# A change to a kernel

A Trainium2 kernel in Tile. Each change is traced through the code before it is run; then its result is given, and at the end why.

## The inputs

From the reference program:

~~~python
D_MODEL = 1024
BATCH = 1
SEQ = 2048
DEPTH = 1
CTX_LEN = 256
GRID_W = 64
HG_HEADS = 8
HG_HEAD_DIM = 128
HG_WIDTH = HG_HEADS * HG_HEAD_DIM
CONV_GROUPS = 8
CONV_WIDTH = 1024
CONV_K = 3
MIX_WIDTH = HG_WIDTH + CONV_WIDTH
HG_COLS = 5 * HG_WIDTH
CONV_COLS = 4 * CONV_WIDTH
IN_COLS = HG_COLS + CONV_COLS
CHUNK = 64
EPS = 1e-6
kernel_name = 'hymba_hgrn2_shortconv_prefix_dit'
_drawn_inputs = setup_inputs
def setup_inputs(seed: int = 0) -> dict:
    key = jax.random.key(seed)
    ks = jax.random.split(key, 13)
    f32 = jnp.float32
    x = jax.random.normal(ks[0], (BATCH, SEQ, D_MODEL), f32)
    c = jax.random.normal(ks[1], (BATCH, D_MODEL), f32)
    ctx = jax.random.normal(ks[2], (BATCH, CTX_LEN, D_MODEL), f32)
    c_ctx = jax.random.normal(ks[3], (D_MODEL,), f32)
    norm_w = 1.0 + 0.02 * jax.random.normal(ks[4], (DEPTH, D_MODEL), f32)
    w_ada = 0.5 * D_MODEL ** -0.5 * jax.random.normal(ks[5], (DEPTH, D_MODEL, 3 * D_MODEL), f32)
    b_ada = 0.02 * jax.random.normal(ks[6], (DEPTH, 3 * D_MODEL), f32)
    w_in = D_MODEL ** -0.5 * jax.random.normal(ks[7], (DEPTH, D_MODEL, IN_COLS), f32)
    hg_lb_logits = 0.1 * jax.random.normal(ks[8], (2, DEPTH + 1, HG_WIDTH), f32)
    hg_onorm_w = 1.0 + 0.02 * jax.random.normal(ks[9], (DEPTH, HG_HEAD_DIM), f32)
    conv_w = CONV_K ** -0.5 * jax.random.normal(ks[10], (DEPTH, CONV_K, CONV_WIDTH), f32)
    w_out = MIX_WIDTH ** -0.5 * jax.random.normal(ks[11], (DEPTH, MIX_WIDTH, D_MODEL), f32)
    final_norm_w = 1.0 + 0.02 * jax.random.normal(ks[12], (D_MODEL,), f32)
    return {'x': x, 'c': c, 'ctx': ctx, 'c_ctx': c_ctx, 'norm_w': norm_w, 'w_ada': w_ada,
            'b_ada': b_ada, 'w_in': w_in, 'hg_lb_logits': hg_lb_logits, 'hg_onorm_w': hg_onorm_w,
            'conv_w': conv_w, 'w_out': w_out, 'final_norm_w': final_norm_w}
def setup_inputs(seed=0):
    import zlib
    import numpy as np
    out = dict(_drawn_inputs(seed))
    spreads = {}
    factors = {'ctx': 64.0,
     'c_ctx': 64.0,
     'norm_w': 6.53,
     'b_ada': 2.905,
     'hg_lb_logits': 33.684,
     'hg_onorm_w': 64.0,
     'final_norm_w': 8.357}
    for name, (base, spread) in spreads.items():
        noise = np.random.default_rng([zlib.crc32(name.encode()), seed]).standard_normal(out[name].shape)
        drawn = base * np.exp(spread * noise) if base else spread * noise
        out[name] = __import__('jax').numpy.asarray(drawn.astype(out[name].dtype))
    for name, factor in factors.items():
        out[name] = (out[name] * factor).astype(out[name].dtype)
    return out
~~~

## The kernel

This version passes the check below. Parts that the changes do not touch are left out, as marked.

~~~python
from contextlib import ExitStack
import numpy as np
import concourse.bass as bass
import concourse.tile as tile
from concourse import mybir
# ... lines 6 to 11 stand in the diff
ALU = mybir.AluOpType
PSUM = bass.MemoryType.PSUM
DRAM = bass.MemoryType.DRAM
P = 128
D = 1024
KT = D // P
SEQ = 2048
CTX = 256
NT = SEQ + CTX
GW = 512
NG = SEQ // GW
NCH = GW // P
HEADS = 8
HG = HEADS * P
NLEV = 7
NSUB = 5
SB = 32
# ... lines 29 to 32 left out
def sub(t, off, dims):
    return bass.AP(t.tensor, t.offset + off, [list(t.ap[0])] + [list(d) for d in dims])
@with_exitstack
def hybrid_layer(ctx: ExitStack, tc, x, c, cx, c_ctx, norm_w, w_ada, b_ada, w_in, lbl, onorm_w, conv_w,
                 w_out, fnorm_w, masks, ident_d, sel_d, out):
    nc = tc.nc
    V, S, G, PE, SY = nc.vector, nc.scalar, nc.gpsimd, nc.tensor, nc.sync
    cp = ctx.enter_context(tc.tile_pool(name="cp", bufs=1))
    sp = ctx.enter_context(tc.tile_pool(name="sp", bufs=8))
    wp = ctx.enter_context(tc.tile_pool(name="wp", bufs=6))
    hp = ctx.enter_context(tc.tile_pool(name="hp", bufs=1))
    rp = ctx.enter_context(tc.tile_pool(name="rp", bufs=10))
    scg = tc.tile_pool(name="scp", bufs=2, side="right")
    scp = scg.__enter__()
    qpg = tc.tile_pool(name="qp", bufs=2)
    qp = qpg.__enter__()
    dp = ctx.enter_context(tc.tile_pool(name="dp", bufs=1, space=DRAM))
    pj = ctx.enter_context(tc.tile_pool(name="pj", bufs=2, space=PSUM))
    pa = ctx.enter_context(tc.tile_pool(name="pa", bufs=3, space=PSUM))
    px = ctx.enter_context(tc.tile_pool(name="px", bufs=3, space=PSUM))
    yT = [dp.tile([P, 2 * HEADS, GW], F32, name=f"yT{g}", tag=f"yT{g}") for g in range(NG)]
    def pj_t(nm):
        return pj.tile([P, 512], F32, tag="pj", name=nm)
    def pa_t(nm):
        return pa.tile([P, 512], F32, tag="pa", name=nm)
    def px_t(nm):
        return px.tile([P, 512], F32, tag="px", name=nm)
    def ring(nm):
        return rp.tile([P, GW], F32, tag="ring", name=nm)
    def q_tile(nm):
        return qp.tile([P, 2, GW], F32, tag="Q", name=nm, bufs=6)
    def f_tile(nm):
        return scp.tile([P, 2, GW], F32, tag="f", name=nm)
    def k_tile(nm):
        return scp.tile([P, 2, GW], F32, tag="K", name=nm)
    def flat(t):
        return t.rearrange("p a b -> p (a b)")
    h_hi = hp.tile([P, KT, NT], F16, name="h_hi")
    h_lo = hp.tile([P, KT, NT], F16, name="h_lo")
    junk = hp.tile([P, D], F16, name="junk")
    def rsqrt(ss, n, inv_n, nm):
        v = sp.tile([P, 16], F32, tag="rs_v", name=f"rsv_{nm}", bufs=2)[:, :n]
        y = sp.tile([P, 16], F32, tag="rs_y", name=f"rsy_{nm}", bufs=4)[:, :n]
        a = sp.tile([P, 16], F32, tag="rs_a", name=f"rsa_{nm}", bufs=2)[:, :n]
        V.tensor_scalar(v, ss, inv_n, EPS, ALU.mult, ALU.add)
        V.tensor_scalar(a.bitcast(I32), v.bitcast(I32), 1, None, ALU.logical_shift_right)
        V.tensor_scalar(y.bitcast(I32), a.bitcast(I32), -1.0, float(0x5F3759DF), ALU.mult, ALU.add)
        for _ in range(3):
            V.scalar_tensor_tensor(a, y, -0.5, y, ALU.mult, ALU.mult)
            V.tensor_tensor(a, a, v, ALU.mult)
            V.scalar_tensor_tensor(y, a, 1.5, y, ALU.add, ALU.mult)
# ... lines 84 to 90 stand in the diff
            st = sp.tile([P, 4], F32, tag="scale", name=f"sc_{nm}", bufs=12)
        sti = st.bitcast(I32)
        V.tensor_scalar(sti[:, 2:3], ps[:, :1].bitcast(I32), 24, None, ALU.logical_shift_right)
        V.tensor_scalar(sti[:, 0:1], sti[:, 2:3], -EXP_UNIT, (204.0 - room) * EXP_UNIT, ALU.mult, ALU.add)
        V.tensor_scalar(sti[:, 1:2], sti[:, 2:3], EXP_UNIT, (50.0 + room) * EXP_UNIT, ALU.mult, ALU.add)
        return st
    def split(st, src, hi, lo):
        S.activation(hi, src, AF.Copy, scale=st[:, 0:1])
        V.scalar_tensor_tensor(lo, src, st[:, 0:1], hi, ALU.mult, ALU.subtract)
    cc = cp.tile([P, KT, 2], F32, name="cc")
    SY.dma_start(cc[:, :, 0], c.rearrange("o (k p) -> p (o k)", p=P))
    S.dma_start(cc[:, :, 1], c_ctx.rearrange("(k p) -> p k", p=P))
    ident = cp.tile([P, P], F32, name="ident")
    nw = cp.tile([P, KT], F32, name="nw")
    bada = cp.tile([P, 2 * KT], F32, name="bada")
    ab = cp.tile([P, 2, 2, KT], F32, name="ab")
    ada = cp.tile([P, 4, 4, 2], F32, name="ada")
    sc32 = cp.tile([P, KT, 32], F32, name="sc32")
    hsc = {}
    def cond():
        sg2 = cp.tile([P, KT, 2], F32, name="sg2")
        V.memset(sc32, 0.0)
        S.activation(sg2, cc, AF.Sigmoid)
        V.tensor_tensor(sc32[:, :, 0:2], cc, sg2, ALU.mult)
    def modulate():
        pada = pa_t("pada")
        for k in range(KT):
            wa = [(f_tile if j == 0 else k_tile)(f"wa{k}{j}") for j in range(2)]
            for j in range(2):
                SY.dma_start(flat(wa[j]), w_ada[0, k * P:(k + 1) * P, j * D:(j + 1) * D])
            for j in range(4):
                PE.matmul(pada[32 * j:32 * j + 32, :], sc32[:, k, :], wa[j // 2][:, j % 2],
                          start=k == 0, stop=k == KT - 1)
        return pada
    def modulate_end(pada):
        ada_r = ring("ada_r")
        V.tensor_copy(ada_r, pada)
        ptr = pa_t("ada_t")
        for q in range(4):
            PE.transpose(ptr[:, q * P:(q + 1) * P], ada_r[:, q * P:(q + 1) * P], ident)
        V.tensor_tensor(ada, ptr.rearrange("p (q j m) -> p j q m", q=4, j=4)[:, :, :, 0:2],
                        sub(bada, 0, [[4, 4], [1, 4], [0, 2]]), ALU.add)
    def affine(m, room):
        adaf = ada.rearrange("p j q m -> p (j q) m")
        habs = cp.tile([P, 1], F32, name=f"habs{m}")
        V.scalar_tensor_tensor(ab[:, m, 0], adaf[:, KT:, m], 1.0, nw, ALU.add, ALU.mult)
        V.tensor_copy(ab[:, m, 1], adaf[:, :KT, m])
        V.tensor_reduce(habs, ab[:, m].rearrange("p a k -> p (a k)"), mybir.AxisListType.X, ALU.add,
                        apply_absolute_value=True)
        hsc[m] = pow2_scale(habs, f"h{m}", keep=True, room=room)
        V.tensor_scalar(ab[:, m], ab[:, m], hsc[m][:, 0:1], None, ALU.mult)
    def norm_group(tok0, ntile, src, row0, m, nm):
        n = ntile * P
        xs = []
        ssq = sp.tile([P, 16], F32, tag="ssq", name=f"ssq_{nm}", bufs=4)
        def load(i):
            mk = q_tile if m == 0 else (f_tile, k_tile)[i]
            xt = flat(mk(f"xt_{nm}{i}"))
            (SY if i % 2 == 0 else S).dma_start(xt, src[0, row0 + i * P: row0 + (i + 1) * P, :])
            xs.append(xt)
        def square(i):
            S.activation(junk, xs[i], AF.Square, accum_out=ssq[:, i:i + 1])
        def norm():
            rstd = rsqrt(ssq[:, :ntile], ntile, 1.0 / D, nm)
            for i in range(ntile):
                V.tensor_scalar(xs[i], xs[i], rstd[:, i:i + 1], None, ALU.mult)
        def turn(k):
            pt = pa_t(f"xT_{nm}{k}")
            for i in range(ntile):
                PE.transpose(pt[:, i * P:(i + 1) * P], xs[i][:, k * P:(k + 1) * P], ident)
            h32 = ring(f"h32_{nm}{k}")
            S.activation(h32[:, :n], pt[:, :n], AF.Identity, bias=ab[:, m, 1, k:k + 1], scale=ab[:, m, 0, k:k + 1])
            hh = h_hi[:, k, tok0:tok0 + n]
            if nm == "x0":
                V.tensor_copy(hh, h32[:, :n])
            else:
                G.tensor_scalar(hh, h32[:, :n], 1.0, 0.0, ALU.mult, ALU.add)
            V.tensor_tensor(h_lo[:, k, tok0:tok0 + n], h32[:, :n], hh, ALU.subtract)
        return ([lambda i=i: load(i) for i in range(ntile)], [lambda i=i: square(i) for i in range(ntile)] + [norm],
                [lambda k=k: turn(k) for k in range(KT)])
    class W:
        pass
    def load_w(col0, nm):
        w = W()
        stage = wp.tile([P, KT, P], F32, tag="stage", name=f"ws_{nm}", bufs=3)
# ... lines 176 to 186 stand in the diff
        for m in range(2):
            V.tensor_tensor(w.sx[:, m:m + 1], w.st[:, 1:2], hsc[m][:, 1:2], ALU.mult)
    Td = [dp.tile([P, 4, 2, KT // 2, GW], F16, name=f"Td{tp}", tag=f"Td{tp}") for tp in range(2)]
    HK = KT // 2
    def combine_steps(tp, k):
        n0 = slice(tp * 2 * GW, tp * 2 * GW + GW)
        n1 = slice(tp * 2 * GW + GW, (tp + 1) * 2 * GW)
        nm = f"{tp}{k}"
        t = {}
        def value(nm_, kk, sl):
            r = t[nm_]
            V.tensor_tensor(r, h_hi[:, kk, sl], h_lo[:, kk, sl], ALU.add)
            return r
        def store(op, src):
            pair = rp.tile([P, 2, GW], F16, tag="ring", name=f"tp{op}_{nm}")
            S.activation(pair[:, 0], src, AF.Copy)
# ... lines 203 to 208 stand in the diff
            t["a"], t["b"] = b[:, 0], b[:, 1]
            a_, b_ = value("a", k, n0), value("b", k, n1)
            V.tensor_tensor(a_, b_, a_, ALU.subtract)
            store(0, a_)
        def two():
            c = buf(1)
            t["c"], t["d"] = c[:, 0], c[:, 1]
            c_ = value("c", HK + k, n1)
            V.tensor_tensor(t["b"], c_, t["b"], ALU.subtract)
            store(2, t["b"])
        def three():
            V.tensor_tensor(t["c"], t["c"], t["a"], ALU.subtract)
            store(1, t["c"])
        def four():
            d_ = value("d", HK + k, n0)
            V.tensor_tensor(d_, d_, t["c"], ALU.subtract)
            store(3, d_)
        return [one, two, three, four]
    ext = W()
    def load_pair(col0, col1, nm):
        w = W()
        stage, rs = [], []
        for i, c0 in enumerate((col0, col1)):
            sg_ = wp.tile([P, KT, P], F32, tag="stage", name=f"ws_{nm}{i}", bufs=3)
            SY.dma_start(sg_, w_in[0, :, c0:c0 + P].rearrange("(k p) n -> p k n", p=P))
            r = sp.tile([P, 1], F32, tag="rowsum", name=f"rsum_{nm}{i}", bufs=4)
            S.activation(junk.rearrange("p (k n) -> p k n", k=KT), sg_, AF.Abs, accum_out=r)
# ... lines 236 to 263 stand in the diff
        for d_ in range(2):
            SY.dma_start(lg[:, d_], lbl[d_].rearrange("l (h p) -> p l h", p=P))
        SY.dma_start(onw, onorm_w.rearrange("o p -> p o"))
        SY.dma_start(cw, conv_w[0].rearrange("j (b p) -> p j b", p=P))
        mx = cp.tile([P, 2, HEADS], F32, name="mx")
        ex = cp.tile([P, 2, 2, HEADS], F32, name="ex")
        V.tensor_tensor(mx, lg[:, :, 0], lg[:, :, 1], ALU.max)
        for l_ in range(2):
            V.tensor_tensor(ex[:, :, l_], lg[:, :, l_], mx, ALU.subtract)
        S.activation(ex, ex, AF.Exp)
        V.tensor_tensor(mx, ex[:, :, 0], ex[:, :, 1], ALU.add)
        V.reciprocal(mx, mx)
        V.tensor_tensor(lb, ex[:, :, 0], mx, ALU.mult)
        V.tensor_scalar(lb1, lb, -1.0, 1.0, ALU.mult, ALU.add)
        m32 = ring("m32")
        SY.dma_start(m32[:, :NSUB * SB], masks)
        V.tensor_copy(sub(mask, 0, [[1, NSUB * SB]]), m32[:, :NSUB * SB])
# ... lines 281 to 284 left out
    mask = qp.tile([P, NSUB, SB], U8, name="mask", bufs=1)
    def mix(t, n, B, np_, off=0):
        return sub(t, off, [[2 * B, np_], [n + B, 2], [1, B]])
    def level_k(kf, cur, n, lev):
# ... lines 289 to 292 left out
        V.tensor_tensor(m, m, sub(cur, nb + 1, [[2, np_], [-(nb + 1), 2], [0, B]]), ALU.mult)
    def level_q(qf, cur, n, lev):
# ... lines 295 to 298 left out
        V.tensor_tensor(m, m, sub(cur, 1, [[2, np_], [nb - 1, 2], [0, B]]), ALU.mult)
    def level_tot(cur, tot, tot7, n, lev, off):
        nb = n >> lev
        dst = tot7 if lev == NLEV - 1 else tot[:, off:off + nb]
        dst = sub(dst, 0, [[1, nb]])
# ... lines 304 to 309 left out
    class Seg:
# ... lines 311 to 341 left out
        def start_levels(s):
            s.tot = ring(f"tot_{s.nm}") if s.small else scp.tile([P, 2 * GW], F32, tag="tot", name=f"tot_{s.nm}",
                                                                 bufs=1)
# ... lines 345 to 385 left out
        def level5(s):
            n = s.n
            s.pt = pa_t(f"A5_{s.nm}")
            for ch in range(NCH):
                for j in range(P // SB):
                    i = j % 2
                    o = ch * P + j * SB
                    c0 = ch * P + (j - i) * SB
# ... lines 394 to 396 left out
        def level6(s):
# ... lines 398 to 408 left out
            for j in range(P // SB):
                js = slice(j * SB, (j + 1) * SB)
# ... lines 411 to 433 left out
    def context_steps(h):
        s = h.ctx
        def states():
            h.S = []
            for i in range(2):
                pt = s.outer(i)
                st = new_state(f"s0_{s.nm}{i}")
                c0, c1 = order(i, 2)
# ... lines 442 to 449 left out
    def scan_steps(h, s):
# ... lines 451 to 464 left out
        def outp():
            po = px_t(f"o_{s.nm}")
# ... lines 467 to 479 left out
    def second_steps(h, j):
# ... lines 481 to 483 left out
        def states():
            if j == 0:
                h.ssq = sp.tile([P, 16], F32, tag="ssq", name=f"ossq{h.hd}", bufs=4)
# ... lines 487 to 495 left out
        def outp():
            po = px_t(f"o2_{s.nm}")
# ... lines 498 to 500 left out
            for ch in range(NCH):
                S.activation(junk[:, :P], s.o[:, ch * P:(ch + 1) * P], AF.Square,
                             accum_out=h.ssq[:, j * NCH + ch:j * NCH + ch + 1])
        return [states, outp]
    def head_rstd(h):
        h.rstd = rsqrt(h.ssq, 16, 1.0 / P, f"o{h.hd}")
# ... lines 507 to 509 left out
        S.activation(s.sg, ps, AF.Sigmoid, scale=w.sx[:, 0:1])
# ... lines 511 to 527 left out
    class Conv:
# ... lines 529 to 549 left out
        def gate(s, ps, w):
            s.sg = ring(f"csg_{s.nm}")
            S.activation(s.sg, ps, AF.Sigmoid, scale=w.sx[:, 0:1])
            V.scalar_tensor_tensor(s.sg, ps, w.sx[:, 0:1], s.sg, ALU.mult, ALU.mult)
        def finish(s):
            V.tensor_tensor(s.sg, s.sg, s.cv, ALU.mult)
            put_y(HEADS + s.b, s.g, s.sg)
        def g_in(s, ps, w):
            s.gate(ps, w)
            s.finish()
    class PairConv:
        def __init__(s, b, tp):
            s.b, s.tp = b, tp
            s.c = [Conv(b, 2 * tp), Conv(b, 2 * tp + 1)]
        def first(s, w):
            sx = w.sx[:, 0:1]
            held = {}
            def through(i, raw):
                c = s.c[i]
                b = s.b
                V.scalar_tensor_tensor(raw, raw, sx, c.cg, ALU.mult, ALU.mult)
                c.conv(raw)
            def c11(ps):
                s.c[0].c_in(ps, w)
            def c21(r):
                through(0, r)
            def c22(r):
                held["h"] = r
            def c12(r):
                S.activation(r, r, AF.Copy, scale=sx)
                s.c[1].cg = r
                through(1, held["h"])
            return c11, c12, c21, c22
        def second(s, w):
            sx = w.sx[:, 0:1]
            def c11(ps):
                s.c[0].b_in(ps, w)
            def c21(r):
                s.c[0].g_in(r, w)
            def c22(r):
                s.c[1].gate(r, w)
            def c12(r):
# ... lines 592 to 598 stand in the diff
        T = ext.T[tp]
        def right(name, hl, k):
            if name == "B11":
                return hs[hl][:, k, n0]
            if name == "B21":
                return hs[hl][:, HK + k, n0]
            if name == "B22":
                return hs[hl][:, HK + k, n1]
# ... lines 607 to 619 stand in the diff
            V.tensor_tensor(r, a, b, ALU.add)
            return r
        a = pj_t(f"sa_{nm}")
        prod(a, "A11", "B11")
        p1 = ring(f"p1_{nm}")
        S.activation(p1, a, AF.Copy)
        b = pa_t(f"sb_{nm}")
        prod(b, "S2", "T2")
        u2 = plus(p1, b, "u2")
        prod(a, "A12", "B21", start=False)
        c11(a)
        c_ = pa_t(f"sc_{nm}")
        prod(c_, "S3", "T3")
        u3 = plus(u2, c_, "u3")
        d = pj_t(f"sd_{nm}")
        prod(d, "S1", "T1")
        c22(plus(u3, d, "c22"))
        e = pa_t(f"se_{nm}")
        prod(e, "A22", "T4")
        V.tensor_tensor(u3, u3, e, ALU.add)
        c21(u3)
        prod(d, "S4", "B22", start=False)
        V.tensor_tensor(u2, u2, d, ALU.add)
        c12(u2)
    late = W()
    late.rs = cp.tile([P, 17], F32, name="wrs")
    ext.T = {}
    pools = []
    def open_pool(nm, bufs):
        g_ = tc.tile_pool(name=nm, bufs=bufs, side="right")
        pools.append(g_)
        return g_.__enter__()
    def load_T(tp, pool):
        ext.T[tp] = pool.tile([P, 3, 2, HK, GW], F16, name=f"T{tp}", bufs=1)
        n1 = slice(tp * 2 * GW + GW, (tp + 1) * 2 * GW)
        for hl, ht in ((0, h_hi), (1, h_lo)):
            SY.dma_start(ht[:, :HK, n1], Td[tp][:, 0, hl])
        for op in (1, 2, 3):
            SY.dma_start(ext.T[tp][:, op - 1], Td[tp][:, op])
    def close_scan():
        scg.__exit__(None, None, None)
        ext.wp2 = open_pool("wp2", 2)
        load_T(0, ext.wp2)
    def close_heads():
        qpg.__exit__(None, None, None)
        op = open_pool("op", 1)
        load_T(1, op)
# ... lines 667 to 680 stand in the diff
        return stage
    def wo_scan(k):
# ... lines 683 to 697 stand in the diff
            for i in range(2):
                SY.dma_start(wa[i], w_ada[0, (k + i) * P:(k + i + 1) * P, 2 * D:])
            for i in range(2):
                for j in range(2):
                    r = 64 * i + 32 * j
                    PE.matmul(pg[0][r:r + 32, :], sc32[:, k + i, :], wa[i][:, j * 512:(j + 1) * 512],
                              start=k == 0, stop=k == KT - 2)
        def end():
            sel = ring("sel")
            SY.dma_start(sel[:, :2 * P], sel_d)
            r = ring("gate_rows")
            V.tensor_copy(r, pg[0])
            for j in range(2):
                SY.dma_start(r[32 * j + 2:32 * j + 3], b_ada[:, 2 * D + j * 512: 2 * D + (j + 1) * 512])
            for j in range(2):
                pt = pa_t(f"gate{j}")
                PE.matmul(pt, sel[:, j * P:(j + 1) * P], r, start=True, stop=True)
                V.tensor_copy(late.gate[:, j * 512:(j + 1) * 512], pt)
        return [lambda k=k: part(k) for k in range(0, KT, 2)] + [end]
    windows = []
    heads = []
    def col(kind, hd):
        return kind * HG + hd * P
    for hd in range(HEADS):
        h = Head()
        h.hd, h.prim, h.segs = hd, hd % 2, []
        heads.append(h)
        h.ctx = Seg(hd, SEQ, CTX, 1, f"c{hd}")
        for i, g in enumerate(order(h.prim, NG)):
            s = Seg(hd, g * GW, GW, 0, f"{hd}_{g}")
            h.segs.append(s)
    def seg_units(h, s):
        u = [(col(ZB_, h.hd), s.tok0, s.n, lambda ps, w: s.gate_in(0, ps, w)),
             (col(ZF_, h.hd), s.tok0, s.n, lambda ps, w: s.gate_in(1, ps, w)),
             (col(V_, h.hd), s.tok0, s.n, s.value_in)]
        if not s.small:
            u.append((col(Q_, h.hd), s.tok0, s.n, s.query_in))
# ... lines 735 to 738 left out
    stretch = [("head", hd, i) for hd in range(HEADS) for i in range(NG)]
    stretch += [("conv", 0, g) for g in range(NG)]
    stretch += [("pair", b, tp) for b in range(1, 8) for tp in range(2)]
    for wi, (kind, a, i) in enumerate(stretch):
        units, chain, extra = [], [], []
# ... lines 744 to 752 left out
        elif kind == "pair":
            pc = PairConv(a, i)
            c0 = cv0 + a * P
            units.append((("pair", c0 + 2 * 1024, c0), i, None, pc.first))
            units.append((("pair", c0 + 1024, c0 + 3 * 1024), i, None, pc.second))
        else:
            cvx = Conv(a, i)
            for j, fn in ((2, cvx.c_in), (0, cvx.h_in), (1, cvx.b_in), (3, cvx.g_in)):
                units.append((cv0 + j * 1024 + a * P, i * GW, GW, fn))
        if wi > 0 and stretch[wi - 1][0] == "head":
            _, pa_h, pi = stretch[wi - 1]
            chain += scan_steps(heads[pa_h], heads[pa_h].segs[pi])
        if prev is not None:
            if i == 1:
                units.append(gate_unit(prev, 0))
                for j in range(NG):
                    extra += second_steps(prev, j)
                extra.append(lambda prev=prev: head_rstd(prev))
            elif i == 2:
                units += [gate_unit(prev, 1), gate_unit(prev, 2)]
                extra += y_steps(prev, 0)
            elif i == 3:
                units.append(gate_unit(prev, 3))
                extra += y_steps(prev, 1) + y_steps(prev, 2)
        tail = heads[-1]
        if kind == "conv":
            if i < 3:
                units += [gate_unit(tail, j) for j in ((0,), (1, 2), (3,))[i]]
            if i == 1:
                for j in range(NG):
                    extra += second_steps(tail, j)
                extra.append(lambda: head_rstd(tail))
            elif i >= 2:
                extra += y_steps(tail, 2 * i - 4) + y_steps(tail, 2 * i - 3)
        older = None
        if kind == "head" and i == 0 and a >= 2:
            older = heads[a - 2]
        if kind == "conv" and i == 0:
            older = heads[-2]
        if older is not None:
            extra += y_steps(older, 3)
        if kind == "head" and a == 0 and i < NG - 1:
# ... lines 795 to 822 stand in the diff
    for st in first[0]:
        st()
    cond()
    SY.dma_start(ident, ident_d)
    for st in first[1]:
        st()
    next_w()
    pada = modulate()
    SY.dma_start(bada, b_ada[0, : 2 * D].rearrange("(k p) -> p k", p=P))
    SY.dma_start(nw, norm_w.rearrange("o (k p) -> p (o k)", p=P))
    modulate_end(pada)
    affine(0, 7)
    next_w()
    for i, st in enumerate(first[2]):
        if i == 4:
            next_w()
        st()
    small_params()
    affine(1, 5)
    next_w()
    ctx_norm = norm_group(SEQ, 2, cx, 0, 1, "c")
    x1_norm = norm_group(GW, NCH, x, GW, 0, "x1")
    for st in ctx_norm[0] + x1_norm[0]:
        st()
    def merge_steps(a, b):
        out_, na, nb = [], len(a), len(b)
        ia = ib = 0
        while ia < na or ib < nb:
            if ib >= nb or (ia < na and ia * nb <= ib * na):
                out_.append(a[ia])
                ia += 1
            else:
                out_.append(b[ib])
                ib += 1
        return out_
    ui = 0
    free = 0
    for wi, (units, chain, extra) in enumerate(windows):
# ... lines 861 to 881 stand in the diff
                    hh = h_hi[:, k, tok0:tok0 + n]
                    PE.matmul(ps[:, :n], w.hi[:, k, :], hh, start=k == 0, stop=False)
                    PE.matmul(ps[:, :n], w.hi[:, k, :], h_lo[:, k, tok0:tok0 + n], start=False, stop=False)
                    PE.matmul(ps[:, :n], w.lo[:, k, :], hh, start=False, stop=k == KT - 1)
                    tick(2 if n == GW else 1)
                fn(ps, w)
            if last[wk] == ui:
# ... lines 889 to 895 stand in the diff
            pace[1] += 1
        if stretch[wi] == ("conv", 0, 1):
# ... lines 898 to 946 stand in the diff
        'conv_w', 'w_out', 'final_norm_w']
def _constants():
    p = np.arange(P)
    diff = (p[:, None] % SB) ^ np.arange(SB)[None, :]
    m = np.zeros((P, NSUB, SB), np.float32)
    for lev in range(NSUB):
        m[:, lev, :] = (diff >> lev) == 1
    sel = np.zeros((P, 2, P), np.float32)
    for j in range(2):
        sel[[32 * j, 64 + 32 * j, 32 * j + 2], j, :] = 1.0
    return {"level_masks": m.reshape(P, NSUB * SB), "identity": np.eye(P, dtype=np.float32),
            "selector": sel.reshape(P, 2 * P)}
def kernel(**inputs):
    import concourse.bacc as bacc
# ... lines 961 to 964 left out
    args = [nc.dram_tensor(n, a.shape, mybir.dt.from_np(a.dtype), kind="ExternalInput").ap()
            for n, a in arrays.items()]
    args.append(nc.dram_tensor("out_0", (1, SEQ, D), F32, kind="ExternalOutput").ap())
# ... lines 968 to 971 left out
~~~

## The check

Each version is built for the chip and then run in the instruction-level simulator with its race detector on. The run must end, and the outputs must be finite and agree with the reference within bounds. A version can fail by a data race, a semaphore race, a deadlock, NaN or inf, wrong values, a read of memory that it has not written, or a refusal by the build. The simulator fills memory that was never written with NaN and refuses most reads of bytes that still belong to an earlier tile. Tile gives a tile its slot at its first write; tiles of one tag take their slots in the order in which the code first writes them, while other ready work may be reordered; a deadlock over slots is found when the kernel is built.

## Change 1, to the kernel above

~~~diff
--- before.py
+++ after.py
@@ -6,6 +6,7 @@
 from concourse._compat import with_exitstack
 F32 = mybir.dt.float32
 F16 = mybir.dt.float16
+BF16 = mybir.dt.bfloat16
 I32 = mybir.dt.int32
 U8 = mybir.dt.uint8
 AF = mybir.ActivationFunctionType
@@ -84,7 +85,9 @@
         return y
     def pow2_scale(rs, nm, keep=False, room=0):
         ps = px_t(f"ss_{nm}")
-        PE.matmul(ps[:, :1], sub(rs, 0, [[0, P]]), rs, start=True, stop=True)
+        rb = sp.tile([P, 1], BF16, tag="rb", name=f"rb_{nm}", bufs=4)
+        V.tensor_copy(rb, rs)
+        PE.matmul(ps[:, :1], sub(rb, 0, [[0, P]]), rb, start=True, stop=True)
         if keep:
             st = cp.tile([P, 4], F32, name=f"sc_{nm}")
         else:
@@ -176,11 +179,12 @@
         SY.dma_start(stage, w_in[0, :, col0:col0 + P].rearrange("(k p) n -> p k n", p=P))
         rs = sp.tile([P, 1], F32, tag="rowsum", name=f"rsum_{nm}", bufs=4)
         S.activation(junk.rearrange("p (k n) -> p k n", k=KT), stage, AF.Abs, accum_out=rs)
-        st = pow2_scale(rs, nm)
-        w.hi = wp.tile([P, KT, P], F16, tag="whi", name=f"wh_{nm}")
-        w.lo = wp.tile([P, KT, P], F16, tag="wlo", name=f"wl_{nm}")
-        split(st, stage, w.hi, w.lo)
-        w.st = st
+        def rest():
+            w.st = pow2_scale(rs, nm)
+            w.hi = wp.tile([P, KT, P], F16, tag="whi", name=f"wh_{nm}")
+            w.lo = wp.tile([P, KT, P], F16, tag="wlo", name=f"wl_{nm}")
+            split(w.st, stage, w.hi, w.lo)
+        w.rest = rest
         return w
     def finish_w(w, nm):
         w.sx = sp.tile([P, 2], F32, tag="sx", name=f"sx_{nm}", bufs=10)
@@ -203,6 +207,7 @@
             V.tensor_tensor(pair[:, 1], src, pair[:, 0], ALU.subtract)
             SY.dma_start(Td[tp][:, op, :, k, :], pair)
         def buf(i):
+            flush()
             return wp.tile([P, 2, GW], F32, tag="stage", name=f"tb{i}_{nm}", bufs=3)
         def one():
             b = buf(0)
@@ -236,28 +241,31 @@
             stage.append(sg_)
             rs.append(r)
         V.tensor_tensor(rs[0], rs[0], rs[1], ALU.add)
-        st = pow2_scale(rs[0], nm)
-        ta = [wp.tile([P, KT, P], F16, tag=f"w{x_}", name=f"w{x_}a_{nm}") for x_ in ("hi", "lo")]
-        tb = [wp.tile([P, KT, P], F16, tag=f"w{x_}", name=f"w{x_}b_{nm}") for x_ in ("hi", "lo")]
-        te = [ext.wp2.tile([P, 3 * HK, P], F16, tag=f"e{x_}", name=f"e{x_}_{nm}") for x_ in ("hi", "lo")]
-        a11, a12 = stage[0][:, :HK], stage[0][:, HK:]
-        a21, a22 = stage[1][:, :HK], stage[1][:, HK:]
-        s1 = rp.tile([P, HK, P], F32, tag="ring", name=f"s1_{nm}")
-        split(st, stage[0], ta[0], ta[1])
-        G.tensor_tensor(s1, a21, a22, ALU.add)
-        split(st, a22, tb[0][:, :HK], tb[1][:, :HK])
-        G.tensor_tensor(a21, a11, a21, ALU.subtract)
-        split(st, s1, tb[0][:, HK:], tb[1][:, HK:])
-        G.tensor_tensor(a11, s1, a11, ALU.subtract)
-        split(st, a21, te[0][:, HK:2 * HK], te[1][:, HK:2 * HK])
-        G.tensor_tensor(a12, a12, a11, ALU.subtract)
-        split(st, a11, te[0][:, :HK], te[1][:, :HK])
-        split(st, a12, te[0][:, 2 * HK:], te[1][:, 2 * HK:])
-        w.ops = {}
-        for i, (tile_, o) in {"A11": (ta, 0), "A12": (ta, HK), "A22": (tb, 0), "S1": (tb, HK), "S2": (te, 0),
-                              "S3": (te, HK), "S4": (te, 2 * HK)}.items():
-            w.ops[i] = [x_[:, o:o + HK] for x_ in tile_]
-        w.st = st
+        def rest():
+            st = pow2_scale(rs[0], nm)
+            ta = [wp.tile([P, KT, P], F16, tag=f"w{x_}", name=f"w{x_}a_{nm}") for x_ in ("hi", "lo")]
+            tb = [wp.tile([P, KT, P], F16, tag=f"w{x_}", name=f"w{x_}b_{nm}") for x_ in ("hi", "lo")]
+            ee = ext.wp2.tile([P, 2, 3 * HK, P], F16, tag="e", name=f"e_{nm}")
+            te = [ee[:, 0], ee[:, 1]]
+            a11, a12 = stage[0][:, :HK], stage[0][:, HK:]
+            a21, a22 = stage[1][:, :HK], stage[1][:, HK:]
+            s1 = rp.tile([P, HK, P], F32, tag="ring", name=f"s1_{nm}")
+            split(st, stage[0], ta[0], ta[1])
+            G.tensor_tensor(s1, a21, a22, ALU.add)
+            split(st, a22, tb[0][:, :HK], tb[1][:, :HK])
+            G.tensor_tensor(a21, a11, a21, ALU.subtract)
+            split(st, s1, tb[0][:, HK:], tb[1][:, HK:])
+            G.tensor_tensor(a11, s1, a11, ALU.subtract)
+            split(st, a21, te[0][:, HK:2 * HK], te[1][:, HK:2 * HK])
+            G.tensor_tensor(a12, a12, a11, ALU.subtract)
+            split(st, a11, te[0][:, :HK], te[1][:, :HK])
+            split(st, a12, te[0][:, 2 * HK:], te[1][:, 2 * HK:])
+            w.ops = {}
+            for i, (tile_, o) in {"A11": (ta, 0), "A12": (ta, HK), "A22": (tb, 0), "S1": (tb, HK), "S2": (te, 0),
+                                  "S3": (te, HK), "S4": (te, 2 * HK)}.items():
+                w.ops[i] = [x_[:, o:o + HK] for x_ in tile_]
+            w.st = st
+        w.rest = rest
         return w
     def small_params():
         lg = cp.tile([P, 2, 2, HEADS], F32, name="lg")
@@ -592,7 +600,7 @@
                 s.c[1].b_in(r, w)
                 s.c[1].finish()
             return c11, c12, c21, c22
-    def seven(w, tp, nm, tick, c11, c12, c21, c22):
+    def conv_right(tp):
         n0 = slice(tp * 2 * GW, tp * 2 * GW + GW)
         n1 = slice(tp * 2 * GW + GW, (tp + 1) * 2 * GW)
         hs = (h_hi, h_lo)
@@ -607,13 +615,15 @@
             if name == "T1":
                 return hs[hl][:, k, n1]
             return T[:, ("T2", "T3", "T4").index(name), hl, k, :]
-        def prod(ps, left, name, start=True):
-            hi, lo = w.ops[left]
-            for k in range(HK):
+        return right
+    def seven(left, right, nk, nm, tick, c11, c12, c21, c22):
+        def prod(ps, lname, name, start=True):
+            hi, lo = left(lname)
+            for k in range(nk):
                 rh = right(name, 0, k)
                 PE.matmul(ps, hi[:, k], rh, start=start and k == 0, stop=False, skip_group_check=not start)
                 PE.matmul(ps, hi[:, k], right(name, 1, k), start=False, stop=False, skip_group_check=not start)
-                PE.matmul(ps, lo[:, k], rh, start=False, stop=k == HK - 1, skip_group_check=not start)
+                PE.matmul(ps, lo[:, k], rh, start=False, stop=k == nk - 1, skip_group_check=not start)
                 tick()
         def plus(a, b, nm_):
             r = ring(f"{nm_}_{nm}")
@@ -667,14 +677,14 @@
         late.gate = op.tile([P, D], F32, name="gate_b")
         late.fw = op.tile([P, D], F32, name="fw")
         SY.dma_start(late.fw, bass.AP(fnorm_w.tensor, fnorm_w.offset, [[0, P], [1, D]]))
-    def wo(hl, k, lo_, n):
-        ht = (h_hi, h_lo)[hl]
-        if k < KT:
-            return ht[:, k, lo_:lo_ + n]
-        if k < 14:
-            return sub(ext.T[0], ((k - KT) * 2 + hl) * D + lo_, [[1, n]])
-        o = SEQ + ((k - 14) * 4 + lo_ // CTX) * NT
-        return sub(ht, o, [[NT, n // CTX], [1, CTX]])
+    deferred = []
+    def settle(w):
+        if w.rest is not None:
+            rest, w.rest = w.rest, None
+            rest()
+    def flush():
+        while deferred:
+            settle(deferred.pop(0)[1])
     def wo_stage(k, nm):
         stage = wp.tile([P, D], F32, tag="stage", name=f"wos_{nm}{k}", bufs=3)
         SY.dma_start(stage, w_out[0, k * P:(k + 1) * P, :])
@@ -683,15 +693,44 @@
         S.activation(junk, wo_stage(k, "a"), AF.Abs, accum_out=late.rs[:, k:k + 1])
     def wo_scale():
         V.tensor_reduce(late.rs[:, 16:17], late.rs[:, :16], mybir.AxisListType.X, ALU.max)
-        late.sc = pow2_scale(late.rs[:, 16:17], "wo", keep=True)
-    def wo_split(k):
-        st = wo_stage(k, "b")
-        if k >= 14:
-            st = st.rearrange("p (a b) -> p a b", b=CTX)
-        split(late.sc, st, wo(0, k, 0, D), wo(1, k, 0, D))
+        late.sc = pow2_scale(late.rs[:, 16:17], "wo", keep=True, room=1)
+    OPS = ("B11", "T2", "B21", "T3", "T1", "T4", "B22")
+    Wd = {o: dp.tile([P, 2, KT, GW], F16, name=f"Wd{o}", tag=f"Wd{o}") for o in OPS}
+    def wo_step(k):
+        def store(op, src):
+            pair = rp.tile([P, 2, GW], F16, tag="ring", name=f"wp{op}_{k}")
+            split(late.sc, src, pair[:, 0], pair[:, 1])
+            SY.dma_start(Wd[op][:, :, k, :], pair)
+        flush()
+        a, b = wo_stage(k, "b"), wo_stage(k + KT, "b")
+        b11, b12, b21, b22 = a[:, :GW], a[:, GW:], b[:, :GW], b[:, GW:]
+        t1 = ring(f"wt1_{k}")
+        V.tensor_tensor(t1, b12, b11, ALU.subtract)
+        store("B11", b11)
+        store("T1", t1)
+        V.tensor_tensor(b11, b22, t1, ALU.subtract)
+        store("B22", b22)
+        V.tensor_tensor(b22, b22, b12, ALU.subtract)
+        store("T2", b11)
+        store("T3", b22)
+        store("B21", b21)
+        V.tensor_tensor(b21, b21, b11, ALU.subtract)
+        store("T4", b21)
+    def wo_at(name, hl, k):
+        i = {"B11": 0, "T2": 1, "T1": 2, "T4": 3}.get(name)
+        if i is not None:
+            return (h_hi, h_lo)[hl][:, k, i * GW:(i + 1) * GW]
+        tile_, row = {"B21": (ext.T[0], hl * KT), "B22": (ext.T[1], hl * KT), "T3": (ext.T[hl], 2 * KT)}[name]
+        return sub(tile_, (row + k) * GW, [[1, GW]])
+    def load_wo(name, hls=(0, 1)):
+        for hl in hls:
+            first_ = wo_at(name, hl, 0)
+            step = wo_at(name, hl, 1).offset - first_.offset
+            SY.dma_start(sub(first_, 0, [[step, KT], [1, GW]]), Wd[name][:, hl])
     def gate_steps():
         pg = []
         def part(k):
+            flush()
             if k == 0:
                 pg.append(pa_t("gate_r"))
             wa = [wp.tile([P, D], F32, tag="stage", name=f"wg{k + i}", bufs=3) for i in range(2)]
@@ -795,28 +834,34 @@
             extra += sum(norm_group((i + 1) * GW, NCH, x, (i + 1) * GW, 0, f"x{i + 1}"), []) if i else []
         if kind == "head" and a >= 2 and i % 2 == 0 and a < 6:
             extra += combine_steps((a - 2) // 2, (a % 2) * 2 + i // 2)
+        if kind == "head" and a >= 6:
+            n = (a - 6) * NG + i
+            extra += [lambda k=k: wo_scan(k) for k in (2 * n, 2 * n + 1)]
         if kind == "pair":
             n = (a - 1) * 2 + i
-            if n < 8:
-                extra += [lambda k=k: wo_scan(k) for k in (2 * n, 2 * n + 1)]
-            elif n == 9:
-                extra += [wo_scale] + gate_steps()
-            elif n == 12:
-                extra += [lambda k=k: wo_split(k) for k in (14, 15)]
-            elif n == 13:
-                extra += [lambda k=k: wo_split(k) for k in range(14)]
+            if n == 0:
+                extra.append(wo_scale)
+            elif n < 9:
+                extra.append(lambda k=n - 1: wo_step(k))
+            elif n == 10:
+                extra += gate_steps()
         windows.append((units, chain, extra))
     uses = [u[0] for units, _, _ in windows for u in units]
     last = {wk: i for i, wk in enumerate(uses)}
     todo = list(dict.fromkeys(uses))
     ws = {}
-    def next_w():
+    def next_w(wait=0):
         if todo:
+            flush()
             wk = todo.pop(0)
             if isinstance(wk, tuple):
                 ws[wk] = load_pair(wk[1], wk[2], f"p{wk[1] // P}")
             else:
                 ws[wk] = load_w(wk, f"{wk // P}")
+            if wait:
+                deferred.append([wait, ws[wk]])
+            else:
+                settle(ws[wk])
     def need(wk):
         return 2 if isinstance(wk, tuple) else 1
     first = norm_group(0, NCH, x, 0, 0, "x0")
@@ -861,21 +906,26 @@
         if wi == 0:
             extra = ctx_norm[1] + ctx_norm[2] + x1_norm[1] + x1_norm[2]
         elif wi == 1:
-            extra = [next_w] + extra + [next_w]
+            extra = [lambda: next_w(12)] + extra + [lambda: next_w(12)]
         steps = merge_steps(chain, extra)
         total = sum(2 * 7 * HK if u[2] is None else KT * (2 if u[2] == GW else 1) for u in units)
         pace = [0, 0]
         def tick(weight=2):
             pace[0] += weight
+            for d_ in deferred:
+                d_[0] -= 1
+            while deferred and deferred[0][0] <= 0:
+                settle(deferred.pop(0)[1])
             while pace[1] < len(steps) and pace[1] * total < pace[0] * len(steps):
                 steps[pace[1]]()
                 pace[1] += 1
         for wk, tok0, n, fn in units:
             w = ws[wk]
+            settle(w)
             if not hasattr(w, "sx"):
                 finish_w(w, f"w{ui}")
             if n is None:
-                seven(w, tok0, f"{ui}", tick, *fn(w))
+                seven(w.ops.get, conv_right(tok0), HK, f"{ui}", tick, *fn(w))
             else:
                 ps = pj_t(f"u{ui}")
                 for k in range(KT):
@@ -889,7 +939,7 @@
                 free += need(wk)
                 while todo and need(todo[0]) <= free and (not isinstance(todo[0], tuple) or hasattr(ext, "wp2")):
                     free -= need(todo[0])
-                    next_w()
+                    next_w(12)
             ui += 1
         while pace[1] < len(steps):
             steps[pace[1]]()
@@ -898,49 +948,103 @@
             close_scan()
         elif stretch[wi] == ("conv", 0, 3):
             close_heads()
+        elif stretch[wi] == ("pair", 7, 0):
+            for o in OPS[:3]:
+                load_wo(o)
+            load_wo("T3", (0,))
     ysc, osc = {}, {}
     def y_scale(g):
         ym = cp.tile([P, 1], F32, name=f"ym{g}")
         V.tensor_reduce(ym, ymax[:, :, g], mybir.AxisListType.X, ALU.max)
-        ysc[g] = pow2_scale(ym, f"y{g}", keep=True)
+        ysc[g] = pow2_scale(ym, f"y{g}", keep=True, room=2)
         osc[g] = cp.tile([P, 1], F32, name=f"osc{g}")
         V.tensor_tensor(osc[g], ysc[g][:, 1:2], late.sc[:, 1:2], ALU.mult)
-    for t in range(SEQ // P):
-        g = t // NCH
-        if t % NCH == 0:
-            y_scale(g)
-        xt = ring(f"fx{t}a"), ring(f"fx{t}b")
-        for j in range(2):
-            SY.dma_start(xt[j], x[0, t * P:(t + 1) * P, j * 512:(j + 1) * 512])
-        yh, yl = [], []
-        for j in range(2):
-            ys = wp.tile([P, 8, P], F32, tag="stage", name=f"ys{t}{j}", bufs=3)
-            SY.dma_start(ys, yT[g][:, j * 8:(j + 1) * 8, (t % NCH) * P:(t % NCH + 1) * P])
-            hi = wp.tile([P, 8, P], F16, tag="whi", name=f"yh{t}{j}")
-            lo = wp.tile([P, 8, P], F16, tag="wlo", name=f"yl{t}{j}")
-            split(ysc[g], ys, hi, lo)
-            yh.append(hi)
-            yl.append(lo)
-        ssq = sp.tile([P, 16], F32, tag="ssq", name=f"fssq{t}", bufs=4)
-        for j in range(2):
+    load_wo("T3", (1,))
+    for o in OPS[4:]:
+        load_wo(o)
+    def out_prep(t):
+        g = t // 2
+        nm = f"o{t}"
+        A, ops = {}, {}
+        opsd[t] = ops
+        def load():
+            if t % 2 == 0:
+                y_scale(g)
+            o0 = (t % 2) * 2 * P
+            for i in ("11", "12", "21", "22"):
+                if i == "22":
+                    A[i] = ext.wp2.tile([P, KT, P], F32, tag="e", name=f"y{i}_{nm}")
+                else:
+                    A[i] = wp.tile([P, KT, P], F32, tag="stage", name=f"y{i}_{nm}", bufs=3)
+            for i in ("11", "21", "22", "12"):
+                c0, r0 = (int(i[1]) - 1) * KT, o0 + (int(i[0]) - 1) * P
+                SY.dma_start(A[i], yT[g][:, c0:c0 + KT, r0:r0 + P])
+        def put(name, src):
+            hi = wp.tile([P, KT, P], F16, tag="whi", name=f"h{name}_{nm}")
+            lo = wp.tile([P, KT, P], F16, tag="wlo", name=f"l{name}_{nm}")
+            split(ysc[g], src, hi, lo)
+            ops[name] = (hi, lo)
+        def sums():
+            s1 = A["s1"] = ext.wp2.tile([P, KT, P], F32, tag="e", name=f"s1_{nm}")
+            V.tensor_tensor(s1, A["21"], A["22"], ALU.add)
+            V.tensor_tensor(A["21"], A["11"], A["21"], ALU.subtract)
+            V.tensor_tensor(A["11"], s1, A["11"], ALU.subtract)
+            put("S2", A["11"])
+        def s4():
+            V.tensor_tensor(A["12"], A["12"], A["11"], ALU.subtract)
+            put("S4", A["12"])
+        return [load, lambda: put("A11", A["11"]), sums, lambda: put("A12", A["12"]), lambda: put("S3", A["21"]),
+                lambda: put("S1", A["s1"]), lambda: put("A22", A["22"]), s4]
+    def out_pair(t, tick):
+        g = t // 2
+        nm = f"o{t}"
+        ops = opsd[t]
+        xt, ssq = [], []
+        for m in range(2):
+            r0 = (2 * t + m) * P
+            xt.append([ring(f"x{m}{j}_{nm}") for j in range(2)])
+            for j in range(2):
+                SY.dma_start(xt[m][j], x[0, r0:r0 + P, j * 512:(j + 1) * 512])
+            ssq.append(sp.tile([P, 16], F32, tag="ssq", name=f"fssq{m}_{nm}", bufs=4))
+        def add(m, j, src, r):
             js = slice(j * 512, (j + 1) * 512)
-            pso = pa_t(f"po{t}{j}")
-            for k in range(16):
-                a, b_ = yh[k // 8][:, k % 8], yl[k // 8][:, k % 8]
-                wh = wo(0, k, j * 512, 512)
-                PE.matmul(pso, a, wh, start=k == 0, stop=False)
-                PE.matmul(pso, a, wo(1, k, j * 512, 512), start=False, stop=False)
-                PE.matmul(pso, b_, wh, start=False, stop=k == 15)
-            r = ring(f"fr{t}{j}")
-            V.scalar_tensor_tensor(r, pso, osc[g], late.gate[:, js], ALU.mult, ALU.mult)
-            V.tensor_tensor(xt[j], xt[j], r, ALU.add)
-            S.activation(junk[:, :512], xt[j], AF.Square, accum_out=ssq[:, j:j + 1])
-        V.tensor_tensor(ssq[:, 2:3], ssq[:, 0:1], ssq[:, 1:2], ALU.add)
-        rstd = rsqrt(ssq[:, 2:3], 1, 1.0 / D, f"f{t}")
-        for j in range(2):
-            js = slice(j * 512, (j + 1) * 512)
-            V.scalar_tensor_tensor(xt[j], xt[j], rstd, late.fw[:, js], ALU.mult, ALU.mult)
-            (SY if j else S).dma_start(out[0, t * P:(t + 1) * P, js], xt[j])
+            V.scalar_tensor_tensor(r, src, osc[g], late.gate[:, js], ALU.mult, ALU.mult)
+            V.tensor_tensor(xt[m][j], xt[m][j], r, ALU.add)
+            S.activation(junk[:, :512], xt[m][j], AF.Square, accum_out=ssq[m][:, j:j + 1])
+        def end(m):
+            V.tensor_tensor(ssq[m][:, 2:3], ssq[m][:, 0:1], ssq[m][:, 1:2], ALU.add)
+            rstd = rsqrt(ssq[m][:, 2:3], 1, 1.0 / D, f"f{m}_{nm}")
+            for j in range(2):
+                js = slice(j * 512, (j + 1) * 512)
+                V.scalar_tensor_tensor(xt[m][j], xt[m][j], rstd, late.fw[:, js], ALU.mult, ALU.mult)
+                r0 = (2 * t + m) * P
+                (SY if j else S).dma_start(out[0, r0:r0 + P, js], xt[m][j])
+        def c12(r):
+            add(0, 1, r, r)
+            end(0)
+        def c21(r):
+            add(1, 0, r, r)
+            end(1)
+        seven(ops.get, wo_at, KT, nm, tick, lambda ps: add(0, 0, ps, ring(f"r_{nm}")), c12, c21,
+              lambda r: add(1, 1, r, r))
+    NP_ = SEQ // P // 2
+    opsd = {}
+    prep = [out_prep(t) for t in range(NP_)]
+    steps = sum(([(p_[0], p_[1])] + [(f_,) for f_ in p_[2:]] for p_ in prep), [])
+    done = [0, 0]
+    def put_next():
+        if done[0] < len(steps):
+            for f_ in steps[done[0]]:
+                f_()
+            done[0] += 1
+    def out_tick():
+        done[1] += 1
+        if done[1] % KT == 0:
+            put_next()
+    for _ in range(6):
+        put_next()
+    for t in range(NP_):
+        out_pair(t, out_tick)
     for g_ in reversed(pools):
         g_.__exit__(None, None, None)
 _INS = ['x', 'c', 'ctx', 'c_ctx', 'norm_w', 'w_ada', 'b_ada', 'w_in', 'hg_lb_logits', 'hg_onorm_w',
~~~

### Trace

1. The diff, hunk by hunk.
 - `BF16` is added. `pow2_scale` copies `rs` into `rb` (sp, tag "rb", 4 slots) and runs its matmul on that.
 - `load_w` moves scale, whi/wlo and split into `rest()`. `buf` flushes before a "stage" tile.
 - `load_pair` gets a `rest()`, and tags "ehi"/"elo" become one tag "e" in `ext.wp2`.
 - `seven` takes `left`, `right` and `nk`, and `conv_right` is split off.
 - `wo`/`wo_split` go. `deferred`, `settle`, `flush`, seven `Wd` DRAM tiles, `wo_step`, `wo_at` and `load_wo` come.
 - `wo_scan` moves to heads 6 and 7. `wo_step` goes to pair windows n = 1..8, gates to n = 10.
 - `next_w(12)` delays `rest` by 12 ticks.
 - The output loop becomes seven-product passes with `out_prep`/`out_pair`. `load_wo` overwrites h and T.

2. `rb`: is the bf16 matmul legal, and does the rounding hurt? Both operands are bf16 in SBUF and PSUM is fp32. Only `logical_shift_right` by 24 of the sum is used, so rounding matters only next to a boundary. `V.tensor_copy(rb, rs)` writes the tile before it is read. Legal.

3. Range: y operands may now be sums of up to four terms (S4 = A12 − A21 − A22 + A11). `room=2` lowers the scale by four, so the old bound on a single y covers the sum. Weights use `room=1`, T4 has four terms, and w_out entries are about 0.02, with a scale near 2^7. No overflow.

4. Algebra. `wo_step` gives T1 = b12−b11, T2 = b22−T1 (in b11), T3 = b22−b12 and T4 = b21−T2, the same signs as `combine_steps`. `out_prep` gives S1 = a21+a22, S3 = a11−a21, S2 = S1−a11 and S4 = a12−S2. Each operand is put before its storage is overwritten. The values agree.

5. Output slots. Six `put_next` calls fill the 6 whi slots (A11, S2, A12, S3, S1, A22). After the 8 ticks of the A11 product, S4 is put into A11's slot, whose reads are already in the code. t = 1's load follows the S2 product, after `s4`, so stage is released. The lag of six holds through the last pass.

6. `load_wo` after ("pair",7,0) writes h columns 0:1024 and T[0]. Window (7,1) reads columns 1024:2048 and T[1]. T has 24 rows of GW: 0–15 for B21 or B22, 16–23 for T3. Disjoint.

7. Deferred loads: can a stage tile be wanted while `rest` is still ahead in the code? `next_w`, `buf`, `wo_step` and `part` all flush. `wo_scan` does not, but in heads 6 and 7 at most one stage slot of three is held by a deferred `load_w`, so the other two circulate. That closes the code order of `rest`. It does not show that a `rest` already issued can finish.

8. Which pairs are loaded when? whi has 6 slots and a pair needs 2. In the conv windows four conv weights and the tail's gate weight are live, so free = 1. The gate's last use is in conv 2, making free = 2, and `wp2` exists since conv 1, so the pair for `first` of b=1 (call it f1) loads. In conv 3, after the units for c and h, `second` of b=1 (s1) loads. After b and g, `first` of b=2 (f2) loads. Three pairs are now ahead of window (1,0).

9. Tag "e": `ext.wp2 = open_pool("wp2", 2)` gives 2 slots. f1 holds one, s1 the other. f2's `ee` needs f1's release. f1 is used in (1,0) and again in (1,1), its last reader being `prod(d, "S4", "B22", start=False)` near the end of the first unit of (1,1), since S4 lies in `te`.

10. What does f2 hold until then? Its `rest` runs at tick 12 in (1,0). `split(st, a21, te[0]...)`, `split(st, a11, te...)` and `split(st, a12, te...)` cannot run without the "e" slot. stage[1] holds a21 and stage[0] holds a11 and a12, so two of the three stage slots stay taken. In the old version `wo_scan` in those windows needed just one stage slot at a time, and the third slot served it.

11. Window (1,1) is n = 1, so `extra` is one `wo_step(0)` and `chain` is empty. `tick` at the first k of A11·B11 has pace[0] = 2, and 0·56 < 2·1 holds, so `wo_step(0)` is issued there, before p1 of the same `seven`. Its `flush()` changes nothing, since f2's `rest` is already issued.

12. `a, b = wo_stage(k, "b"), wo_stage(k + KT, "b")` needs two stage slots. `a` gets the third. `b` waits for a stage slot held by f2. `t1`, the B11 pair and the T1 pair depend only on `a`, so they go ahead. `V.tensor_tensor(b11, b22, t1, ...)` and `store("B22", b22)` need `b`, so the B22 pair, tag "ring", cannot have its first write.

13. Could the `seven` go on meanwhile? `p1 = ring(...)` has tag "ring" and is written later in the code than the B22 pair. Tiles of one tag are first written in code order, so p1 cannot be written. `prod(a, "A12", "B21", start=False)` overwrites PSUM that p1's copy must read first. u2, u3 and the c22 ring tile are also behind in the same tag. `plus(u3, d, "c22")` must read d before S4·B22 accumulates on d. So S4·B22 cannot run.

14. The cycle: `b` stage ← f2's splits ← "e" slot ← f1's S4 product ← p1, u2, u3 and c22 rings ← B22 pair ← `b` stage. Could `a` free a slot? It is read by `store("T2", b11)`, which needs `b`. Could s1 free its "e" slot? Its last use follows f1's in (1,1), in a `seven` that needs rings too. Ten ring slots do not help, because the order within the tag blocks, not their number. The cycle is complete.

15. Remaining: SBUF growth is only four small "rb" slots, as "e" at 6144 B equals the two former tiles. The total cannot be formed.

16. Weighing: algebra, ranges, overwrites and output slots close. The slot cycle at `wo_step(0)` in ("pair",1,1) follows on every schedule that keeps code order within a tag, and is met when the kernel is built. The forecast is a deadlock over slots.

Verdict before the run: it deadlocks (chance of passing: 8 in 100).

### Result

The version deadlocked.

~~~text
DeadlockException: Deadlock detected!
Tile e_p58_16371 (needed by I-16382, InstActivation from kernel.py::101) is waiting for a slot of tag 'e' of pool 'wp2' (bufs=2); all of that tag's slots are held by e_p49_16247, e_p57_16138.
Tile wos_b8_16581 (needed by I-16582, InstDMACopy from kernel.py::690) is waiting for a slot of tag 'stage' of pool 'wp' (bufs=3); all of that tag's slots are held by wos_b0_16579, ws_p580_16283, ws_p581_16287.
Tile sa_203_16733 (needed by I-16734, InstMatmult from kernel.py::624) is waiting for a slot of tag 'pj' of pool 'pj' (bufs=2); all of that tag's slots are held by sa_202_16575, sd_202_16671.
Tile sb_203_16748 (needed by I-16749, InstMatmult from kernel.py::624) is waiting for a slot of tag 'pa' of pool 'pa' (bufs=3); all of that tag's slots are held by sb_202_16627, sc_202_16656, se_202_16686.
If the tiles on a line above must be live at the same time, raise bufs= for their tag or give some of them another tag.
  line 1072, in kernel: with tile.TileContext(nc) as tc:
~~~

## Trying a fix

Steps 9 to 14 found this cycle. The message shows it: `e_p58` waits on `e_p49` and `e_p57` (bufs=2), `wos_b8` on `wos_b0`, `ws_p580` and `ws_p581` (bufs=3). Three pairs exceed tag "e". Counting a pair as three of six delays each load until an "e" slot is released in code.

~~~diff
--- before.py
+++ after.py
@@ -864,5 +864,5 @@
                 settle(ws[wk])
     def need(wk):
-        return 2 if isinstance(wk, tuple) else 1
+        return 3 if isinstance(wk, tuple) else 1
     first = norm_group(0, NCH, x, 0, 0, "x0")
     for st in first[0]:
~~~

Six loads precede the accounting, so at most two pairs are live. The first loads after c in conv 3, the second after g, and each later one after a pair's last product, before its own first unit. Their `rest` then needs only released slots, and `wo_step` gets both stage tiles. No space is added. The remaining risk is a fault in the new output loop that the deadlock hid; its slot order closes when recounted. Chance of passing: 83 in 100.

The patched version passed the check.

The pass confirms that holding back the third pair removes the cycle, and the new output loop passes too, though the patched version was not run on a chip. The patch cures the fault. It gives up the third pair's early load and the splits that need no "e" slot, leaving two "whi" slots unused by pairs. A third "e" slot is another place to mend, at 6144 B more per partition, untested for space. That the first pair waits for conv 3 rests partly on left-out `gate_unit`.

## Why change 1 failed

The rule comes from the check's text and, for `bufs`, from the message: tiles of one tag are first written in code order, within `bufs` slots. A prefetch whose slot is released only later in the code can therefore stop steps between. Before the change the same early prefetch stood, with two slots each for "ehi" and "elo", but `wo_scan` needed one stage slot at a time.

On a chip. The build stops while the instructions are being ordered, so no program exists and nothing reaches a chip.

The trace in hindsight. Steps 8 to 14 decided it, step 12 above all: two stage tiles at once, one slot free. The message confirms the holders of "e" and "stage".

Step 11 is false in "0·56 < 2·1": window (1,1) has two units of 2·7·4 = 56, so `total` is 112; 0 < 2 still holds and the step is issued at the first tick. Its single-step `extra` and empty `chain` also rest on left-out lines.

Step 13's "overwrites PSUM" is loose: with `start=False` the A12·B21 product adds onto `a`, so p1's copy must still read first. The message names no ring tile, so step 13's ring link is read from the printed code and the rule on first writes; the message fits it, as every "pj" and "pa" slot is still held by a tile of unit 202. The patched version passed with the lines of steps 2 to 6 unchanged.

To carry over. When a step starts taking two slots of a tag at once, check whether a prefetch can hold the others while it waits on a second tag's slots, and whether what frees that second tag comes later in code order than the step.
